# A change to a kernel

A Trainium2 kernel in raw Bass. Each change is traced through the code before it is run; then its result is given, and at the end why.

## The inputs

From the reference program:

~~~python
D_MODEL = 1024
BATCH = 1
SEQ = 256
DEPTH = 2
ROPE_THETA = 10000.0
MLA_HEADS = 8
MLA_NOPE_DIM = 64
MLA_ROPE_DIM = 32
MLA_V_DIM = 64
MLA_Q_RANK = 768
MLA_KV_RANK = 256
Q_BLOCK = 128
NSA_HEADS = 8
NSA_GROUPS = 2
NSA_HEADS_PER_GROUP = NSA_HEADS // NSA_GROUPS
NSA_HEAD_DIM = 64
CMP_BLOCK = 32
CMP_STRIDE = 16
CMP_HIDDEN = 2 * NSA_HEAD_DIM
SEL_BLOCK = 64
SEL_TOPN = 16
WINDOW = 512
NSA_Q_CHUNK = 64
FORCE_SCORE = 1e9
PEER_HEADS = 8
PEER_KEY_DIM = 128
PEER_N_KEYS = 128
PEER_N_EXPERTS = PEER_N_KEYS * PEER_N_KEYS
PEER_TOPK = 16
PEER_TOKEN_CHUNK = 128
DEEPNORM_ALPHA = (2 * DEPTH) ** 0.25
DEEPNORM_BETA = (8 * DEPTH) ** -0.25
LN_EPS = 1e-5
RMS_EPS = 1e-6
NEG_BIG = -1e30
MLA_MIX = MLA_HEADS * MLA_V_DIM
NSA_MIX = NSA_HEADS * NSA_HEAD_DIM
IN_WIDTHS = (MLA_Q_RANK, MLA_KV_RANK, MLA_ROPE_DIM, NSA_MIX,
             6 * NSA_GROUPS * NSA_HEAD_DIM, 3 * NSA_HEADS, 2 * D_MODEL)
IN_WIDTH = sum(IN_WIDTHS)
kernel_name = "hybrid_mla_nsa_peer_deepnorm"
~~~

The reference program's inputs, by name, type and shape:

~~~text
x: float32 [1, 256, 1024]
positions: int32 [1, 256]
ln_in_g: float32 [1024]
ln_in_b: float32 [1024]
w_in: float32 [2, 1024, 4408]
mla_q_norm: float32 [2, 768]
mla_w_uq: float32 [2, 768, 768]
mla_kv_norm: float32 [2, 256]
mla_w_ukv: float32 [2, 256, 1024]
nsa_cmp_k_pe: float32 [2, 32, 64]
nsa_cmp_k_w1: float32 [2, 2048, 128]
nsa_cmp_k_w2: float32 [2, 128, 64]
nsa_cmp_v_pe: float32 [2, 32, 64]
nsa_cmp_v_w1: float32 [2, 2048, 128]
nsa_cmp_v_w2: float32 [2, 128, 64]
w_branch_mla: float32 [2, 512, 1024]
w_branch_nsa: float32 [2, 512, 1024]
w_out: float32 [2, 1024, 1024]
ln1_g: float32 [2, 1024]
ln1_b: float32 [2, 1024]
peer_w_query: float32 [2, 1024, 1024]
peer_sub_keys: float32 [2, 8, 2, 128, 64]
peer_u: float32 [2, 16384, 1024]
peer_v: float32 [2, 16384, 1024]
ln2_g: float32 [2, 1024]
ln2_b: float32 [2, 1024]
~~~

## The kernel

This version passes the check below. Parts that the changes do not touch are left out, as marked.

~~~python
from contextlib import ExitStack
import numpy as np
import concourse.bass as bass
from concourse import mybir
F32 = mybir.dt.float32
F32R = mybir.dt.float32r
I32 = mybir.dt.int32
U32 = mybir.dt.uint32
BF16 = mybir.dt.bfloat16
ALU = mybir.AluOpType
ACT = mybir.ActivationFunctionType
AX = mybir.AxisListType
P = 128
SEQ, D, DEPTH = 256, 1024, 2
TT = SEQ // P
DK = D // P
HEADS = 8
NOPE, ROPE, VDIM = 64, 32, 64
# ... lines 19 to 24 left out
NKEYS, TOPK = 128, 16
# ... lines 26 to 44 left out
SLOTS = 4
# ... lines 46 to 53 left out
T_BR = T_MG + N_MG - 2
# ... lines 55 to 57 left out
FRONT = T_PQ + N_PQ
T_U = FRONT
T_V = T_U + NKEYS
# ... lines 61 to 64 left out
A_LAT, A_RMS, A_B, A_HID, A_KCVC, A_CS, A_ATT, A_BR, A_PQ, A_SCR, A_U, A_G = (
# ... lines 66 to 68 left out
O_USE = [A_ATT + ATT_ORDER.index(f"O{k}") for k in range(8)]
BR_USE = [A_ATT + ATT_ORDER.index("M0")] + [A_BR + c for c in range(N_BR - 1)]
MG_USE = [10, 11, 14, 15, 16, 18, 22, 23] + [A_ATT + ATT_ORDER.index(f"F{k}") for k in range(8)]
NACC = 222
R_RMS, R_HID, R_KCVC, R_CS, R_O, R_SCR, R_G = 0, 2, 4, 5, 7, 15, 23
# ... lines 74 to 79 stand in the diff
JB, TB = 4, 4
X_XT, X_CD, X_NQ, X_KT, X_Q, X_K, X_HT, X_PC, X_AT, X_XT2, X_PK = 0, 4, 6, 8, 10, 14, 18, 20, 24, 42, 44
NTR = 46
W_A, W_UQ, W_UKV, W_OUT, W_V = range(5)
NWIDE = 5
R_LAT, R_LN1, R_LN2 = TT, TT + 1, 2 * TT + 1
OPEN = 1
# ... lines 87 to 99 left out
def score_bank(acc, tr, wide, c, p):
    if c % 2 == 0:
        return wide[:, c // 2, 512 * p:512 * p + 512]
# ... lines 103 to 105 left out
    first = n // SLOTS * SLOTS
    return first + (0, 2, 3, 1)[n - first] if first + SLOTS - 1 in OWN else n
class First(int):
    pass
FIRST = First(0)
def width_of(n):
# ... lines 112 to 117 stand in the diff
        self.apart = apart
    def link(self, ins):
        ins.then_inc(self.sem, 1)
# ... lines 121 to 133 left out
def build(nc, t, out):
    with ExitStack() as ctx:
        def sem(name):
            return ctx.enter_context(nc.semaphore(name))
        base = 16512
        def at(name, shape, dt, offset):
            return nc.alloc_sbuf_tensor_at(name, shape, dt, offset=base + offset)
        K = 1024
        big = at("big", [P, NKEYS // JB, SEQ // TB, JB, TB], F32, 0)
# ... lines 143 to 168 left out
        nqT = at("nqT", [P, HEADS // 2, SEQ], F32, 68 * K)
        nkT = at("nkT", [P, 4, SEQ], F32, 76 * K)
        cmpT = at("cmpT", [P, 4, SEQ], F32, 80 * K)
        blk = at("blk", [P, 2, 16, GROUPS * NCMP], F32, 84 * K)
        w1 = at("w1", [P, 2, 16, P], F32, 112 * K)
        gates = at("gates", [P, 16, SEQ], F32, 88 * K)
        sq = at("sq", [P, 8, SEQ], F32, 104 * K)
        nk_tok = at("nk_tok", [P, TT, 4, 2, HD], F32, 44 * K)
        sc = at("sc", [P, 2, 4, SEQ], F32, 104 * K)
        pT = at("pT", [P, 2, 2, 512], F32, 112 * K)
        hid_n = at("hid_n", [P, 2, P], F32, 104 * K)
        pcT = at("pcT", [16, HEADS, SEQ], F32, 120 * K)
# ... lines 181 to 188 stand in the diff
        w_lo = at("w_lo", [P, SLOTS, SEQ], F32R, o + 20 * K)
        raw = at("raw", [P, SLOTS, 1024], F32, o + 24 * K)
        lo = at("lo", [P, SLOTS, 1024], F32R, o + 24 * K)
        hi = at("hi", [P, SLOTS, 1024], F32R, o + 40 * K)
# ... lines 193 to 269 left out
        acc = ctx.enter_context(nc.psum_tensor("acc", [P, 2, 512], F32))
        tr = ctx.enter_context(nc.psum_tensor("tr", [P, 2, 512], F32))
        wide = ctx.enter_context(nc.psum_tensor("wide", [P, TT, 1024], F32))
# ... lines 273 to 276 left out
        slot_free = [sem(f"slot_free{s}") for s in range(SLOTS)]
        acc_ready = sem("acc_ready")
        acc_read = [sem("acc_read0"), sem("acc_read1")]
# ... lines 280 to 293 left out
        scores_copied = sem("scores_copied")
# ... lines 295 to 323 left out
        quarter_read = sem("quarter_read")
# ... lines 325 to 336 left out
        dve_step = sem("dve_step")
        route_step = sem("route_step")
        ln_step = sem("ln_step")
# ... lines 340 to 345 stand in the diff
        table_added = sem("table_added")
        gates_loaded = [sem(f"gates_loaded{s}") for s in range(SLOTS)]
        own_gates_loaded = sem("own_gates_loaded")
# ... lines 349 to 352 left out
        def _(sp):
            for free in slot_free:
# ... lines 355 to 361 left out
            def load(l, src, first, turns, skip=0, gated=False):
                with sp.Fori(0, turns) as q:
                    for s in range(SLOTS):
                        turn = l * TURNS + (q + first // SLOTS)
                        sp.wait_ge(slot_free[s], OPEN + turn)
# ... lines 367 to 369 left out
            def load_tile(l, n, src):
                s = n % SLOTS
                sp.wait_ge(slot_free[s], OPEN + l * TURNS + n // SLOTS)
                sp.dma_start(raw[:, s], src).then_inc(loaded[s], 16)
            def load_part(l, n, width):
                s = n % SLOTS
                sp.wait_ge(slot_free[s], OPEN + l * TURNS + n // SLOTS)
                sp.dma_start(raw[:, s, :width], t["front"][l, n, :, :width]).then_inc(loaded[s], 16)
            def load_past_own(l, first):
                for n in range(first, first + SLOTS):
                    if n == first + SLOTS - 1:
                        sp.wait_ge(slot_free[SLOTS - 1], OPEN + l * TURNS + n // SLOTS)
                        sp.sem_inc(loaded[SLOTS - 1], 16)
                    load_tile(l, n, t["front"][l, n])
            for l in range(DEPTH):
# ... lines 385 to 399 left out
                for c in range(N_BR):
                    n = T_BR + c
                    sp.wait_ge(slot_free[n % SLOTS], OPEN + l * TURNS + n // SLOTS)
# ... lines 403 to 429 left out
        def _(pool):
# ... lines 431 to 456 left out
            for l in range(DEPTH):
                pool.wait_ge(slot_free[SLOTS - 1], OPEN + l * TURNS)
# ... lines 459 to 461 left out
                def load_w1(q):
                    c, part = divmod(q, 4)
                    pool.dma_start(w1[:, c, 4 * part:4 * part + 4], t["cmp_w1"][l, :, c, 4 * part:4 * part + 4]).then_inc(w1_loaded, 16)
                for q, n in enumerate((T_A + 4, T_A + 6)):
                    pool.wait_ge(slot_free[n % SLOTS], OPEN + l * TURNS + n // SLOTS + 1)
                    load_w1(q)
                for first, chunks in ((0, range(1, 6)), (6, range(7, 8))):
                    for c in chunks:
                        pool.wait_ge(sq_done, l * N_LAT + c + 1)
                        nc.gpsimd.tensor_tensor(sq[:, first], sq[:, first], sq[:, c], ALU.add).then_inc(sq_sum, 1)
# ... lines 472 to 476 left out
                for q, n in ((6, T_B), (7, T_B + 2)):
                    pool.wait_ge(slot_free[n % SLOTS], OPEN + l * TURNS + n // SLOTS + 1)
# ... lines 479 to 487 left out
                for u in range(TABLED):
                    pool.wait_ge(spots_ready, l * TABLED + u + 1)
                    for k in range(TOPK):
                        pool.indirect_dma_start(table[l], bass.IndirectOffsetOnAxis(spots[:, u, k:k + 1], 0),
                                                picks[:, 2, 0, u * TOPK + k:u * TOPK + k + 1], None,
                                                compute_op=ALU.add).then_inc(table_added, 16)
# ... lines 494 to 500 left out
                pool.wait_ge(quarter_read, l + 1)
                pool.sem_inc(apart, 1)
                differences(FIRST, 1)
                pool.wait_ge(slot_free[(T_V - 1) % SLOTS], OPEN + l * TURNS + (T_V - 1) // SLOTS + 1)
# ... lines 505 to 507 left out
                with pool.Fori(1, NG // HOTS) as i:
# ... lines 509 to 511 left out
                def times_gates(first, last):
                    with pool.Fori(first, last) as i:
                        for e in range(SLOTS):
                            c = e + AHEAD
                            s = c % SLOTS
                            pool.wait_ge(gates_loaded[s], (l * (NKEYS // SLOTS - (s == SLOTS - 1)) + (i + (c // SLOTS + 1))) * 16)
                            part = big[:, i + c // JB, :NG, c % JB]
                            nc.gpsimd.tensor_tensor(part, part, gt[:, s].rearrange("p (g t) -> p g t", t=TB),
# ... lines 520 to 525 stand in the diff
                    pool.wait_ge(w_lo_done, l * NWHOLE + 48 + 28 * r)
                    pool.dma_start(ln_par[:, r], t["ln"][l * 2 + 2, r].partition_broadcast(P)).then_inc(ln_loaded, 16)
                times_gates(19, NKEYS // SLOTS - 1)
                pool.wait_ge(own_gates_loaded, (l + 1) * 16)
                own_part = big[:, NKEYS // JB - 1, :NG, JB - 1]
                nc.gpsimd.tensor_tensor(own_part, own_part, own_gt[:].rearrange("p (g t) -> p g t", t=TB),
# ... lines 532 to 535 left out
        def _(act):
            def split_hi(l, q, s, width=1024):
                act.wait_ge(loaded[s], (l * TURNS + q + 1) * 16)
                nc.scalar.activation(hi[:, s, :width], raw[:, s, :width], ACT.Identity).then_inc(hi_done, 1)
            def split_own_hi(l, nth):
                act.wait_ge(own_loaded, (l * 2 + nth + 1) * 16)
                nc.scalar.activation(own_hi[:], own_raw[:], ACT.Identity).then_inc(hi_done, 1)
# ... lines 543 to 547 left out
            def tile_used(l, q, s):
                act.wait_ge(slot_free[s], OPEN + l * TURNS + q + 1)
            def tr_copy(l, i, dst, src):
                act.wait_ge(tr_ready, l * NTR + i + 1)
                nc.scalar.activation(dst, src, ACT.Identity).then_inc(tr_read[i % 2], 1)
# ... lines 553 to 556 left out
            nc.scalar.activation(ident_r[:], ident[:], ACT.Identity).then_inc(masks_ready, 1)
            nc.scalar.activation(causal_r[:], causal[:], ACT.Identity).then_inc(masks_ready, 1)
            for l in range(DEPTH):
                warm_up(ACT.Gelu, l * 2 + 1)
                def transposed_hi(first, tt, dst):
                    for cg in range(2):
# ... lines 563 to 568 left out
                        nc.scalar.activation(dst(2 * tt + cg), src.rearrange("p (c t) -> p c t", c=4),
                                             ACT.Identity).then_inc(tr_hi, 1)
# ... lines 571 to 585 left out
                for c in range(N_LAT):
                    tile_used(l, (T_LAT + c) // SLOTS, (T_LAT + c) % SLOTS)
                    nc.scalar.activation(sq[:, c], acc[:, c % 2, :SEQ], ACT.Square).then_inc(sq_done, 1)
# ... lines 589 to 593 left out
                def gate_copy(c, split=True):
                    n, use = MG_TILE[c], MG_USE[c]
                    tile_used(l, n // SLOTS, n % SLOTS)
                    nc.scalar.activation(gates[:, c], acc[:, use % 2, :SEQ], ACT.Identity).then_inc(acc_read[use % 2], 1)
# ... lines 598 to 613 left out
                def heads_copy(i, part, width, bank, scale=1.0):
                    act.wait_ge(tr_ready, l * NTR + i + 1)
                    nc.scalar.activation(part, tr[:width, bank].rearrange("p (h t) -> p h t", h=4), ACT.Identity,
                                         scale=scale).then_inc(tr_read[bank], 1)
# ... lines 618 to 627 left out
                nc.scalar.activation(hid_n[:nb, 0], acc[:nb, A_HID % 2, :P], ACT.Gelu).then_inc(acc_read[A_HID % 2], 1)
                act.wait_ge(acc_ready, l * NREADY + R_HID + 2)
                nc.scalar.activation(hid_n[:nb, 1], wide[:nb, 1, :P], ACT.Gelu).then_inc(hid_ready, 1)
# ... lines 631 to 643 left out
                def copy_o(oi):
                    act.wait_ge(acc_ready, l * NREADY + R_O + oi + 1)
                    tt, i = divmod(oi, 4)
                    bank = O_USE[oi] % 2
                    nc.scalar.activation(oT_hi[:, i // 2, 2 * (i % 2):2 * (i % 2) + 2, tt * P:(tt + 1) * P],
                                         acc[:, bank, :256].rearrange("p (c t) -> p c t", c=2), ACT.Identity).then_inc(o_hi, 1)
# ... lines 650 to 670 left out
                for u in range(NU + 1):
                    if u == NU - 1:
                        for c in (N_MG - 2, N_MG - 1):
                            act.wait_ge(acc_read[MG_USE[c] % 2], OPEN + l * (NACC // 2) + MG_USE[c] // 2 + 1)
# ... lines 675 to 692 left out
                for q in range(4):
                    tile_step(l, T_BR + 4 + q)
                    act.wait_ge(mix_sum, l * 4 + q + 1)
                    nc.scalar.activation(xT_hi[:, 2 * q:2 * q + 2], mix[:, q % 2, 0].rearrange("p (f t) -> p f t", f=2),
                                         ACT.Identity).then_inc(mix_hi, 1)
# ... lines 698 to 702 left out
                warm_up(ACT.Gelu, l * 2 + 2)
                with act.Fori(0, N_PQ // SLOTS) as i:
                    for e in range(SLOTS):
                        tile_used(l, (i + (T_PQ + e) // SLOTS), (T_PQ + e) % SLOTS)
                        nc.scalar.activation(pqT[:, i * SLOTS + e], acc[:, e % 2, :SEQ],
                                             ACT.Identity).then_inc(acc_read[e % 2], 1)
                        split_hi(l, (i + (T_PQ + e + AHEAD) // SLOTS), (T_PQ + e + AHEAD) % SLOTS)
                for nth, c in enumerate(SCORE_ORDER):
                    act.wait_ge(acc_ready, l * NREADY + R_SCR + 2 * nth + 1)
                    ins = nc.scalar.activation(scr[:, 4 * c:4 * c + 4, 0:P],
                                               score_bank(acc, tr, wide, c, 0).rearrange("p (u n) -> p u n", u=4), ACT.Identity)
                    if c == 1:
# ... lines 715 to 720 stand in the diff
                    nc.scalar.activation(big[:, i * 2 + e // JB, :, e % JB], acc[:, e % 2, :SEQ].rearrange("p (g t) -> p g t", t=TB),
                                         ACT.Gelu).then_inc(acc_read[e % 2], 1)
                def after_gelu(i, e):
                    n = T_U + e + AHEAD
                    split_hi(l, (i * 2 + n // SLOTS), n % SLOTS)
                def unit_gates_exp(u):
                    act.wait_ge(route_step, route_base(l, u + 1))
                    part = picks[:, 2, 0, u * TOPK:(u + 1) * TOPK]
                    nc.scalar.activation(part, part, ACT.Exp, accum_out=usum[:, u:u + 1]).then_inc(unit_exp, 1)
# ... lines 730 to 743 stand in the diff
                    nc.scalar.activation(rows_i(i, e), rows_i(i, e), ACT.Abs).then_inc(distance_done, 1)
                def one_hot(i, e):
                    act.wait_ge(distance_done, l * NG + (i * HOTS + (e + 1)))
                    nc.scalar.activation(rows_i(i, e), rows_i(i, e), ACT.Relu, bias=ones[:, 0:1],
                                         scale=-1.0).then_inc(hot_i_ready, 1)
                for e in range(8):
                    if e == 7:
# ... lines 751 to 757 stand in the diff
                    if e < 7:
                        after_gelu(NKEYS // 8 - 1, e)
                one_hot(FIRST, 1)
# ... lines 761 to 764 left out
                with act.Fori(1, NG // HOTS - 1) as i:
# ... lines 766 to 771 left out
                def split_w_half_hi(j, tt):
                    g = slice(tt * NG, (tt + 1) * NG)
                    nc.scalar.activation(w_hi[:, j, tt * P:(tt + 1) * P].rearrange("p (g t) -> p g t", t=TB), big[:, 0, g, j],
                                         ACT.Identity).then_inc(w_half_hi, 1)
# ... lines 776 to 784 left out
                def split_w_hi(i, c, s):
                    act.wait_ge(gates_applied, l * NKEYS + (i * SLOTS + (c + 1)))
                    nc.scalar.activation(w_hi[:, s].rearrange("p (g t) -> p g t", t=TB), big[:, i + c // JB, :, c % JB],
                                         ACT.Identity).then_inc(w_hi_done, 1)
                for b in range(2):
                    act.wait_ge(acc_read[b], OPEN + l * (NACC // 2) + NACC // 2)
# ... lines 791 to 805 left out
                nc.scalar.activation(own_w_hi[:].rearrange("p (g t) -> p g t", t=TB), big[:, NKEYS // JB - 1, :, JB - 1],
                                     ACT.Identity).then_inc(w_hi_done, 1)
        @block.vector
        def _(dve):
            def split_lo(l, q, s):
                dve.wait_ge(hi_done, l * NT + q * SLOTS + s + 1)
                nc.vector.tensor_tensor(lo[:, s], raw[:, s], hi[:, s].bitcast(F32), ALU.subtract).then_inc(lo_done, 1)
            def split_lo_of(l, n):
# ... lines 814 to 817 left out
                else:
                    w = slice(0, width_of(n))
                    nc.vector.tensor_tensor(lo[:, s, w], raw[:, s, w], hi[:, s, w].bitcast(F32), ALU.subtract).then_inc(lo_done, 1)
# ... lines 821 to 825 left out
            def tile_used(l, q, s):
                dve.wait_ge(slot_free[s], OPEN + l * TURNS + q + 1)
# ... lines 828 to 835 left out
            def transposed_lo(layer, nth, g):
# ... lines 837 to 840 left out
                part = (slice(None), slice(4 * cg, 4 * cg + 4), slice(tt * P, (tt + 1) * P))
                nc.vector.tensor_tensor(xT_lo[part], src.rearrange("p (c t) -> p c t", c=4), xT_hi[part].bitcast(F32),
                                        ALU.subtract).then_inc(tr_read[cg] if narrow else wide_x_read, 1)
            def normalise(tt, nth, loads, chain, meanwhile=None):
                nc.vector.tensor_scalar(var[:, tt:tt + 1], mv[:, tt, 1:2], LN_EPS, None, ALU.add).then_inc(var_ready, 1)
# ... lines 846 to 851 left out
                for c in range(2):
                    half = slice(512 * c, 512 * c + 512)
                    nc.vector.scalar_tensor_tensor(out=xs[:, tt, half], in0=xs[:, tt, half], scalar=rstd[:, tt:tt + 1],
                                                   in1=ln_par[:, 1, half], op0=ALU.mult, op1=ALU.add).then_inc(x_ready, 1)
# ... lines 856 to 870 left out
            nc.vector.tensor_scalar(ones_b[:], iota[:], 0.0, 1.0, ALU.mult, ALU.add).then_inc(whole_ready, 1)
            for l in range(DEPTH):
# ... lines 873 to 891 left out
                if l == 0:
# ... lines 893 to 907 left out
                    nc.vector.tensor_scalar(ang[:, 1], ang[:, 1], -1.0, float(np.pi / 2), ALU.mult, ALU.add).then_inc(angles_ready, 1)
# ... lines 909 to 932 left out
                def sin_products(tt):
# ... lines 934 to 939 left out
                    nc.vector.tensor_copy(v_win[:, tt], wide[:, tt, ROT * HD:]).then_inc(wide_read[tt], 1)
# ... lines 941 to 948 left out
                for c in range(N_LAT):
                    dve.wait_ge(lat_hi, l * N_LAT + c + 1)
                    nc.vector.scalar_tensor_tensor(out=cq_lo[:, c], in0=acc[:, c % 2, :SEQ], scalar=lat_g[:, c:c + 1],
                                                   in1=cq_hi[:, c].bitcast(F32), op0=ALU.mult,
                                                   op1=ALU.subtract).then_inc(acc_read[c % 2], 1)
# ... lines 954 to 965 left out
                nc.vector.tensor_scalar(var[:, 0:TT], acc[:, 0, 0:TT], 1.0 / Q_RANK, RMS_EPS, ALU.mult,
                                        ALU.add).then_inc(acc_read[0], 1)
                dve.wait_ge(acc_ready, l * NREADY + R_RMS + 2)
                st.link(nc.vector.tensor_scalar(var[:, TT:2 * TT], acc[:, 1, 0:TT], 1.0 / KV_RANK, RMS_EPS, ALU.mult, ALU.add))
                nc.vector.tensor_copy(gsum[:, 0:TT], acc[:, 1, 0:TT]).then_inc(acc_read[1], 1)
# ... lines 971 to 1001 left out
                for tt in range(TT):
                    dve.wait_ge(wide_read[tt], OPEN + l * NWIDE + W_UQ + 1)
                    part = q_tok[:, tt, :, NOPE:]
# ... lines 1005 to 1018 left out
                for tt in range(TT):
                    dve.wait_ge(acc_read[tt], OPEN + l * (NACC // 2) + (A_B + tt) // 2 + 1)
# ... lines 1021 to 1031 left out
                nc.vector.tensor_copy(vc[:NCMP], acc[:NCMP, b, 64:64 + GROUPS * HD].rearrange(
                    "p (g d) -> p g d", g=GROUPS)).then_inc(acc_read[b], 1)
# ... lines 1034 to 1036 left out
                for tt in range(TT):
                    for par in range(2):
# ... lines 1039 to 1041 left out
                        if tt == TT - 1:
                            ins.then_inc(acc_read[par], 1)
                for par in range(2):
                    dve.wait_ge(acc_read[par], OPEN + l * (NACC // 2) + A_CS // 2 + 1)
# ... lines 1046 to 1085 left out
                def output_lo(oi):
                    tt, i = divmod(oi, 4)
                    bank = O_USE[oi] % 2
                    dve.wait_ge(o_hi, l * 8 + oi + 1)
                    part = (slice(None), i // 2, slice(2 * (i % 2), 2 * (i % 2) + 2), slice(tt * P, (tt + 1) * P))
                    nc.vector.tensor_tensor(oT_lo[part], acc[:, bank, :256].rearrange("p (c t) -> p c t", c=2),
                                            oT_hi[part].bitcast(F32), ALU.subtract).then_inc(acc_read[bank], O_STEPS[oi])
                def branch_out(c, dst):
# ... lines 1094 to 1097 left out
                    nc.vector.tensor_tensor(dst.rearrange("p (f t) -> p f t", f=2), acc[:, b].rearrange("p (f t) -> p f t", f=2),
                                            gates[:, 8 * e + 2 * q:8 * e + 2 * q + 2], ALU.mult).then_inc(acc_read[b], 1)
# ... lines 1100 to 1118 left out
                def mixed_lo(q):
                    dve.wait_ge(mix_hi, l * 4 + q + 1)
                    nc.vector.tensor_tensor(xT_lo[:, 2 * q:2 * q + 2], mix[:, q % 2, 0].rearrange("p (f t) -> p f t", f=2),
                                            xT_hi[:, 2 * q:2 * q + 2].bitcast(F32), ALU.subtract).then_inc(mixed_ready, 1)
                for q in range(4):
# ... lines 1124 to 1126 left out
                    for use in (BR_USE[q], BR_USE[4 + q]):
                        dve.wait_ge(acc_read[use % 2], OPEN + l * (NACC // 2) + use // 2 + 1)
                    nc.vector.tensor_tensor(mix[:, q % 2, 0], y_mla[:, q], mix[:, q % 2, 1], ALU.add).then_inc(mix_sum, 1)
# ... lines 1130 to 1133 left out
                def add_and_norm(nth, last_tile, use, request, loads, meanwhile=None, summed=None):
                    for tt in range(TT):
# ... lines 1136 to 1139 left out
                        nc.vector.scalar_tensor_tensor(out=xs[:, tt], in0=xs[:, tt], scalar=ALPHA, in1=wide[:, tt],
                                                       op0=ALU.mult, op1=ALU.add).then_inc(wide_read[tt], 1)
# ... lines 1142 to 1156 left out
                for nth, c in enumerate(SCORE_ORDER):
# ... lines 1158 to 1160 left out
                    if c == 1:
                        ins.then_inc(acc_read[1], 2)
                    else:
                        ins.then_inc(scores_copied, 1)
                dve.wait_ge(scores_copied, l * 6 + 6)
                for b in range(2):
                    dve.wait_ge(acc_read[b], OPEN + l * (NACC // 2) + A_U // 2)
                dve.sem_inc(apart, 1)
                def route(i, turn, splits):
# ... lines 1170 to 1175 left out
                    stages = [
# ... lines 1177 to 1198 left out
                        [lambda: nc.vector.tensor_reduce(unit_places, r_eq[:], AX.X, ALU.add)],
                    ]
                    u = i - 1
                    if 0 <= u < TABLED:
                        tabled = picks[:, 2, 0, u * TOPK:(u + 1) * TOPK]
                        stages[9].append(lambda: nc.vector.reciprocal(usum[:, u:u + 1], usum[:, u:u + 1]))
                        stages[10] += [
                            lambda: nc.vector.tensor_scalar(tabled, tabled, usum[:, u:u + 1], None, ALU.mult),
                            lambda: nc.vector.scalar_tensor_tensor(
                                out=expert[:], in0=picks[:, 0, 0, u * TOPK:(u + 1) * TOPK], scalar=128.0,
                                in1=picks[:, 1, 0, u * TOPK:(u + 1) * TOPK], op0=ALU.mult, op1=ALU.add)]
                    split_after = [round((len(stages) - 1) * (e + 0.5) / len(splits)) for e in range(len(splits))]
                    for g, stage in enumerate(stages):
                        if g == 9 and 0 <= u < TABLED:
                            dve.wait_ge(unit_exp, l * TABLED + u + 1)
                        for ins in stage:
                            rt.mark(ins())
                        if g == 11 and 0 <= u < TABLED:
                            nc.vector.tensor_scalar(spots[:, u], expert[:], 128.0, token[:], ALU.mult, ALU.add).then_inc(spots_ready, 1)
                        for e in splits:
                            if split_after[e - splits[0]] == g:
# ... lines 1220 to 1229 stand in the diff
                route(NKEYS // 8 - 1, NKEYS // 8 - 2, range(4, 11))
                nc.vector.tensor_copy(gsum[:, 0:1], gsum[:, 0:1]).then_inc(best_ready, 1)
                nc.vector.tensor_copy(places_b[:], picks[:, 1, 1]).then_inc(whole_ready, 1)
                dve.wait_ge(gate_exp, l + 1)
                g = picks[:, 2, 1].rearrange("p (h k) -> p h k", k=TOPK)
                st.link(nc.vector.tensor_reduce(gsum[:, :HEADS], g, AX.X, ALU.add))
# ... lines 1236 to 1238 left out
                after_route(NKEYS // 8 - 1, 3)
                tr_copy(l, X_PK, picksT[:, 0], tr[:, X_PK % 2, :P])
                after_route(NKEYS // 8 - 1, 4)
                tr_copy(l, X_PK + 1, picksT[:, 1], tr[:, (X_PK + 1) % 2, :P])
                for e in range(5, 7):
                    after_route(NKEYS // 8 - 1, e)
# ... lines 1245 to 1247 left out
                def gated_rows(i, e):
                    dve.wait_ge(apart_j_ready, l * NG + (i * HOTS + (e + 1)))
                    nc.vector.scalar_tensor_tensor(
                        out=rows_j(i, e), in0=wide[:, e % HOTS // 2, 512 * (e % 2):512 * (e % 2) + 512].rearrange("p (t j) -> p t j", t=4),
                        scalar=0.0, in1=picksT[:, 1, bass.ds(i * (4 * HOTS) + 4 * e, 4)].unsqueeze(2).broadcast_to([P, 4, P]),
                        op0=ALU.is_equal, op1=ALU.mult).then_inc(hot_j_ready, 1)
                def times_gates(i, c, s):
                    dve.wait_ge(gates_loaded[s], (l * (NKEYS // SLOTS - (s == SLOTS - 1)) + (i + (c // SLOTS + 1))) * 16)
                    part = big[:, i + c // JB, :NG, c % JB]
                    nc.vector.tensor_tensor(part, part, gt[:, s].rearrange("p (g t) -> p g t", t=TB),
                                            ALU.mult).then_inc(gates_applied, 1)
                gated_rows(FIRST, 0)
                dve.wait_ge(quarter_read, l + 1)
                dve.sem_inc(apart, 1)
                gated_rows(FIRST, 1)
                tile_used(l, (T_V - 1) // SLOTS, (T_V - 1) % SLOTS)
                dve.sem_inc(apart, 1)
                def gate_gelu(i, e):
                    dve.wait_ge(acc_ready, l * NREADY + R_G + 1 + (i * HOTS + e))
                    part = big[:, :, bass.ds(i * HOTS + (NG + e), 1)].rearrange("p a g j t -> p (a g) j t")
                    nc.vector.tensor_tensor(part, acc[:, e % 2].rearrange("p (t a j) -> p a j t", t=TB, j=JB), part,
# ... lines 1269 to 1274 stand in the diff
                    gated_rows(FIRST, e + 2) if e < 2 else gated_rows(1, e - 2)
                    gate_gelu(0, e)
                with dve.Fori(1, NG // HOTS - 1) as i:
# ... lines 1278 to 1280 left out
                def split_w_half_lo(j, tt, nth):
                    g = slice(tt * NG, (tt + 1) * NG)
                    dve.wait_ge(w_half_hi, l * 4 + nth + 1)
                    part = w_hi[:, j, tt * P:(tt + 1) * P].bitcast(F32).rearrange("p (g t) -> p g t", t=TB)
                    nc.vector.tensor_tensor(w_lo[:, j, tt * P:(tt + 1) * P].rearrange("p (g t) -> p g t", t=TB), big[:, 0, g, j],
                                            part, ALU.subtract).then_inc(w_half_lo, 1)
# ... lines 1287 to 1293 left out
                def split_w_lo(i, c, s):
                    dve.wait_ge(w_hi_done, l * NWHOLE + (i * SLOTS + (c - 1)))
                    part = w_hi[:, s].bitcast(F32).rearrange("p (g t) -> p g t", t=TB)
                    nc.vector.tensor_tensor(w_lo[:, s].rearrange("p (g t) -> p g t", t=TB), big[:, i + c // JB, :, c % JB], part,
                                            ALU.subtract).then_inc(w_lo_done, 1)
                for b in range(2):
                    dve.wait_ge(acc_read[b], OPEN + l * (NACC // 2) + NACC // 2)
# ... lines 1301 to 1307 stand in the diff
                        n = T_V + e + AHEAD
                        split_lo(l, (i + n // SLOTS), n % SLOTS)
                        split_w_lo(i, e + AHEAD, n % SLOTS)
                for e in range(SLOTS):
# ... lines 1312 to 1317 left out
                nc.vector.tensor_tensor(own_w_lo[:].rearrange("p (g t) -> p g t", t=TB), big[:, NKEYS // JB - 1, :, JB - 1],
                                        own_w_hi[:].bitcast(F32).rearrange("p (g t) -> p g t", t=TB), ALU.subtract).then_inc(w_lo_done, 1)
# ... lines 1320 to 1324 left out
        def _(pe_):
            mm = nc.tensor.matmul
# ... lines 1327 to 1330 left out
            def tile_ready(l, q, s):
                pe_.wait_ge(lo_done, l * NT + q * SLOTS + s + 1)
            def acc_free(l, use):
                pe_.wait_ge(acc_read[use % 2], OPEN + l * (NACC // 2) + use // 2)
# ... lines 1335 to 1339 left out
            def columns_tile(s, xh, xl, bank, part=None):
                for k in range(DK):
                    c = slice(k * P, (k + 1) * P)
                    dst = acc[:, bank, :SEQ]
                    mm(dst, lo[:, s, c], xh[:, k], start=k == 0, stop=False)
                    mm(dst, hi[:, s, c], xl[:, k], start=False, stop=False)
# ... lines 1346 to 1351 stand in the diff
                for tt in tts:
                    tok = slice(tt * P, (tt + 1) * P)
                    for k, (a, w) in enumerate(((al, w_hi_part), (ah, w_lo_part), (ah, w_hi_part))):
                        for h, off in enumerate(offsets):
                            ins = mm(wide[:, tt, 512 * h:512 * h + width], a[:, tok], w[:, off:off + width],
                                     start=first and k == 0, stop=last and k == 2)
                if TT - 1 in tts:
                    ins.then_inc(slot_free[s], 1)
                elif last:
                    ins.then_inc(half_ready, 1)
            for free in (*acc_read, *tr_read, *wide_read):
# ... lines 1363 to 1365 left out
            def keep_clock(dst, n):
                for _ in range(n):
                    mm(dst, ident_r[:], causal_r[:].unsqueeze(1).broadcast_to([P, 4, P]), start=True, stop=True)
            keep_clock(acc[:, 1], 20)
            for l in range(DEPTH):
# ... lines 1371 to 1388 left out
                def first_tile(n, bank, first, nth):
# ... lines 1390 to 1400 left out
                    ins.then_inc(slot_free[s], 1)
# ... lines 1402 to 1441 left out
                for k in range(2):
                    tile_ready(l, 0, k)
                    product(k, 0, xT_hi, lo)
                    product(k, 1, xT_hi, lo).then_inc(slot_free[k], 1)
# ... lines 1446 to 1465 left out
                def latent_ready(c):
                    pe_.wait_ge(acc_read[c % 2], OPEN + l * (NACC // 2) + (A_LAT + c) // 2 + 1)
# ... lines 1468 to 1484 left out
                for q in range(N_B):
# ... lines 1486 to 1497 left out
                    ins.then_inc(slot_free[s], 1)
# ... lines 1499 to 1542 left out
                pe_.wait_ge(acc_read[A_HID % 2], OPEN + l * (NACC // 2) + A_HID // 2 + 1)
# ... lines 1544 to 1557 left out
                pe_.wait_ge(acc_read[b], OPEN + l * (NACC // 2) + A_KCVC // 2 + 1)
# ... lines 1559 to 1603 left out
                def outputs(u):
                    kind, hg, tt, oi, trs = unit(u)
                    bank = O_USE[oi] % 2
# ... lines 1607 to 1636 left out
                def branch_tile(c):
                    n, bank = T_BR + c, BR_USE[c] % 2
# ... lines 1639 to 1648 left out
                    ins.then_inc(slot_free[s], 1)
                def outputs_read(oi):
                    use = O_USE[oi]
                    pe_.wait_ge(acc_read[use % 2], OPEN + l * (NACC // 2) + use // 2 + 1)
# ... lines 1653 to 1698 left out
                def pq_tile(i, e):
                    s, q = (T_PQ + e) % SLOTS, (T_PQ + e) // SLOTS
                    pe_.wait_ge(acc_read[e % 2], OPEN + l * (NACC // 2) + (i * 2 + (A_PQ + e) // 2))
                    tile_ready(l, (i + q), s)
                    columns_tile(s, xT_hi, xT_lo, e % 2)
# ... lines 1704 to 1709 left out
                for c in SCORE_ORDER:
                    if c == 0:
                        for b in range(2):
                            pe_.wait_ge(acc_read[b], OPEN + l * (NACC // 2) + A_PQ // 2 + 2)
                    elif c == 1:
                        for b in range(2):
                            pe_.wait_ge(acc_read[b], OPEN + l * (NACC // 2) + A_SCR // 2)
                    for r in range(4):
                        for p in range(2):
                            rows = slice(p * HD, (p + 1) * HD)
                            tt, h = divmod(4 * c + r, HEADS)
                            ins = mm(score_bank(acc, tr, wide, c, p)[:, r * P:(r + 1) * P], pqT[rows, h, tt * P:(tt + 1) * P], keys[rows, h],
# ... lines 1722 to 1728 stand in the diff
                    columns_tile(s, xT_hi, xT_lo, e % 2, part)
                def apart_j(i, e, fresh):
                    dst = wide[:, e // 2, 512 * (e % 2):512 * (e % 2) + 512].rearrange("p (t j) -> p t j", t=4)
                    ins = mm(dst, places_b[:], next_b[:, bass.ds(i * (4 * HOTS) + 4 * e, 4)].unsqueeze(2).broadcast_to([P, 4, P]),
                             start=fresh, stop=not fresh, skip_group_check=True)
                    if fresh:
# ... lines 1735 to 1745 stand in the diff
                    if e == 5:
                        pe_.wait_ge(picks_ready, l + 1)
# ... lines 1748 to 1753 stand in the diff
                def gates_of(i, e):
                    pe_.wait_ge(acc_read[e % 2], OPEN + l * (NACC // 2) + (i * 2 + (A_G + e) // 2))
                    pe_.wait_ge(hot_i_ready, l * NG + (i * HOTS + (e + 1)))
                    pe_.wait_ge(hot_j_ready, l * NG + (i * HOTS + (e + 1)))
                    for r in range(4):
                        ins = mm(acc[:, e % 2, r * P:(r + 1) * P], rows_i(i, e)[:, r], rows_j(i, e)[:, r], start=True, stop=True)
# ... lines 1760 to 1766 left out
                with pe_.Fori(1, NG // HOTS - 1) as i:
# ... lines 1768 to 1770 left out
                def v_tile(i, e, first, last, tts=range(TT)):
                    s, q = (T_V + e) % SLOTS, (T_V + e) // SLOTS
                    pe_.wait_ge(w_lo_done, l * NWHOLE + (i * SLOTS + (e - 1)))
                    tile_ready(l, (i + q), s)
# ... lines 1775 to 1801 left out
def lay_out(a):
    L = DEPTH
    w_in = a["w_in"]
    def columns(w, first, width=P):
        part = w[:, first:first + width]
# ... lines 1807 to 1861 left out
~~~

## The check

Each version is built for the chip and then run in the instruction-level simulator with its race detector on. The run must end, and the outputs must be finite and agree with the reference within bounds. A version can fail by a data race, a semaphore race, a deadlock, NaN or inf, wrong values, a read of memory that it has not written, or a refusal by the build. The simulator fills memory that was never written with NaN and refuses most reads of bytes that still belong to an earlier tile.

## Change 1, to the kernel above

~~~diff
--- before.py
+++ after.py
@@ -74,6 +74,7 @@
 NG = P // 4
 NREADY = R_G + NG
 TABLED = HEADS
+SUMMED = NKEYS - 2
 BLANKS = 8
 NTABLE = TABLED * TOPK * 16
 HOTS = 4
@@ -112,6 +113,8 @@
     if T_UQ <= n < T_UQ + N_UQ:
         return HEADS * QKD
     return 2 * WB if T_B <= n < T_B + N_B else 1024
+def u_bank(acc, wide, e):
+    return acc[:, e % 2] if e % 4 < 2 else wide[:, 0, 512 * (e % 2):512 * (e % 2) + 512]
 class Steps:
     def __init__(self, eng, sem, base, per_pass, apart=None):
         self.eng, self.sem, self.base, self.per_pass, self.n = eng, sem, base, per_pass, 0
@@ -181,8 +184,8 @@
         scr = at("scr", [P, 16, 2 * NKEYS], F32, 112 * K)
         o = 128 * K
         xs = at("xs", [P, TT, D], F32, o)
-        xT_hi = at("xT_hi", [P, DK, SEQ], F32R, o + 8 * K)
-        xT_lo = at("xT_lo", [P, DK, SEQ], F32R, o + 16 * K)
+        xT = at("xT", [P, 2, DK, SEQ], F32R, o + 8 * K)
+        xT_hi, xT_lo = xT[:, 0], xT[:, 1]
         hot_i = at("hot_i", [P, HOTS, 4, P], F32, o + 8 * K)
         hot_j = at("hot_j", [P, HOTS, 4, P], F32, o + 16 * K)
         w_hi = at("w_hi", [P, SLOTS, SEQ], F32R, o + 16 * K)
@@ -340,6 +343,7 @@
         pool_step = sem("pool_step")
         warm_step = sem("warm_step")
         stored = sem("stored")
+        gelu_done = sem("gelu_done")
         table_blank = sem("table_blank")
         unit_exp = sem("unit_exp")
         spots_ready = sem("spots_ready")
@@ -520,6 +524,7 @@
                                                     ALU.mult).then_inc(gates_applied, 1)
                 for b in range(2):
                     pool.wait_ge(acc_read[b], OPEN + l * (NACC // 2) + A_G // 2)
+                pool.wait_ge(gelu_done, (l + 1) * SUMMED)
                 pool.wait_ge(gates_applied, l * NKEYS + AHEAD)
                 for r in range(2):
                     times_gates((0, 12)[r], (12, 19)[r])
@@ -715,6 +720,10 @@
                         ins.then_inc(acc_read[0], 2)
                     else:
                         ins.then_inc(scores_copied, 1)
+                def gelu_sum(i, e):
+                    act.wait_ge(acc_read[e % 2], OPEN + l * (NACC // 2) + (i * 4 + ((A_U + e) // 2 + 1)))
+                    part = big[:, i * 2 + e // JB, :, e % JB]
+                    nc.scalar.activation(part, part, ACT.Gelu).then_inc(gelu_done, 1)
                 def gelu_tile(i, e):
                     n = T_U + e
                     tile_used(l, (i * 2 + n // SLOTS), n % SLOTS)
@@ -730,14 +739,14 @@
                 after_gelu(0, 0)
                 for i in range(TABLED):
                     for e in range(8):
-                        gelu_tile(i, e)
                         if i + e > 0:
+                            gelu_sum(i, e - 1)
                             after_gelu(i, e)
                         if e == 6:
                             unit_gates_exp(i)
                 with act.Fori(TABLED, NKEYS // 8 - 1) as i:
                     for e in range(8):
-                        gelu_tile(i, e)
+                        gelu_sum(i, e - 1)
                         after_gelu(i, e)
                 def distances(i, e):
                     act.wait_ge(differences_ready, l * NG + (i * HOTS + (e + 1)))
@@ -751,7 +760,10 @@
                         distances(FIRST, 0)
                         one_hot(FIRST, 0)
                         distances(FIRST, 1)
-                    gelu_tile(NKEYS // 8 - 1, e)
+                    if e < 7:
+                        gelu_sum(NKEYS // 8 - 1, e - 1)
+                    if e >= 6:
+                        gelu_tile(NKEYS // 8 - 1, e)
                     if e == 3:
                         act.wait_ge(best_ready, l + 1)
                         nc.scalar.activation(picks[:, 2, 1], picks[:, 2, 1], ACT.Exp).then_inc(gate_exp, 1)
@@ -1220,10 +1232,18 @@
                                 after_route(turn, e)
                         rt.settle()
                     rt.end()
-                def after_route(i, e):
+                def u_sum(i, e):
+                    n = T_U + e
+                    tile_used(l, (i * 2 + n // SLOTS), n % SLOTS)
+                    halves = u_bank(acc, wide, e).rearrange("p (h g t) -> p h g t", h=2, t=TB)
+                    nc.vector.tensor_tensor(big[:, i * 2 + e // JB, :, e % JB], halves[:, 0], halves[:, 1],
+                                            ALU.add).then_inc(acc_read[e % 2], 1)
+                def after_route(i, e, summed=True):
+                    if summed:
+                        u_sum(i, e - 1)
                     n = T_U + e + AHEAD
                     split_lo(l, (i * 2 + n // SLOTS), n % SLOTS)
-                after_route(0, 0)
+                after_route(0, 0, False)
                 route(0, 0, (1, 2, 3))
                 for i in range(NKEYS // 8 - 2):
                     route(i + 1, i, range(4, 12))
@@ -1269,6 +1289,7 @@
                                             ALU.mult).then_inc(acc_read[e % 2], 1)
                 for b in range(2):
                     dve.wait_ge(acc_read[b], OPEN + l * (NACC // 2) + A_G // 2)
+                dve.wait_ge(gelu_done, (l + 1) * SUMMED)
                 for c in range(2):
                     times_gates(0, c, c)
                 for e in range(HOTS):
@@ -1301,7 +1322,7 @@
                 for j in range(2):
                     split_w_half_lo(j, 1, 2 + j)
                 times_gates(0, 2, 2)
-                after_route(NKEYS // 8 - 1, 7)
+                after_route(NKEYS // 8 - 1, 7, False)
                 split_w_lo(0, 2, 2)
                 with dve.Fori(0, NKEYS // SLOTS - 2) as i:
                     for e in range(SLOTS):
@@ -1346,6 +1367,15 @@
                     ins = mm(dst, hi[:, s, c], xh[:, k], start=False, stop=k == DK - 1)
                     if part is not None and k == 3:
                         ins.then_inc(part, 1)
+                ins.then_inc(slot_free[s], 1)
+            def summed_tile(s, bank, part=None):
+                for k in range(DK):
+                    c = slice(k * P, (k + 1) * P)
+                    if k < DK - 1:
+                        mm(bank, hi[:, s, c], xT[:, :, k], start=k == 0, stop=False)
+                    ins = mm(bank[:, :SEQ], lo[:, s, c], xT_hi[:, k], start=False, stop=False)
+                    if k == DK - 1:
+                        ins = mm(bank, hi[:, s, c], xT[:, :, k], start=False, stop=True)
                 ins.then_inc(slot_free[s], 1)
             def rows_tile(s, ah, al, first, last, width, offsets, tts=range(TT), hi_lo=None):
                 w_hi_part, w_lo_part = hi_lo if hi_lo is not None else (hi[:, s], lo[:, s])
@@ -1722,7 +1752,12 @@
                                      start=True, stop=True)
                             if r == 3:
                                 ins.then_inc(acc_ready, 1)
-                def u_tile(i, e, part=None):
+                def u_tile(i, e, uses_between):
+                    s, q = (T_U + e) % SLOTS, (T_U + e) // SLOTS
+                    pe_.wait_ge(acc_read[e % 2], OPEN + l * (NACC // 2) + (i * 4 + ((A_U + e) // 2 - uses_between)))
+                    tile_ready(l, (i * 2 + q), s)
+                    summed_tile(s, u_bank(acc, wide, e))
+                def whole_tile(i, e, part=None):
                     s, q = (T_U + e) % SLOTS, (T_U + e) // SLOTS
                     pe_.wait_ge(acc_read[e % 2], OPEN + l * (NACC // 2) + (i * 4 + (A_U + e) // 2))
                     tile_ready(l, (i * 2 + q), s)
@@ -1735,11 +1770,18 @@
                         ins = mm(dst, ones_b[0:1], minus_iota[0:1].unsqueeze(1).broadcast_to([1, 4, P]),
                                  start=False, stop=True, skip_group_check=True)
                     ins.then_inc(apart_j_ready, 1)
-                with pe_.Fori(0, NKEYS // 8 - 1) as i:
+                for e in range(8):
+                    if e == 2:
+                        pe_.wait_ge(scores_copied, l * 6 + 6)
+                    u_tile(0, e, 0 if e < 2 else 1)
+                with pe_.Fori(1, NKEYS // 8 - 1) as i:
                     for e in range(8):
-                        u_tile(i, e)
+                        u_tile(i, e, 1)
                 for e in range(8):
-                    u_tile(NKEYS // 8 - 1, e, quarter_read if e == 7 else None)
+                    if e < 6:
+                        u_tile(NKEYS // 8 - 1, e, 1)
+                    else:
+                        whole_tile(NKEYS // 8 - 1, e, quarter_read if e == 7 else None)
                     if e == 4:
                         pe_.wait_ge(best_ready, l + 1)
                         transpose_heads(X_PK, [picks[:, 0, 1]], P)
@@ -1748,6 +1790,8 @@
                         transpose_heads(X_PK + 1, [picks[:, 2, 1]], P)
                     if e == 6:
                         pe_.wait_ge(whole_ready, 4 + l + 1)
+                        for b in range(2):
+                            pe_.wait_ge(acc_read[b], OPEN + l * (NACC // 2) + (A_U + NKEYS - 4) // 2)
                         wide_free(l, W_V)
                         for q in range(HOTS):
                             apart_j(0, q, True)
~~~

### Trace

1. Hunks in order.
 - Constants: `SUMMED = NKEYS - 2` = 126.
 - `u_bank`: tiles with e%4 of 0 or 1 use acc[0] or acc[1]; 2 or 3 use the two halves of wide[:, 0].
 - SBUF: `xT` [P, 2, 8, 256] at o+8K; `xT_hi` and `xT_lo` become its slices.
 - New semaphore `gelu_done`.
 - Pool waits for `gelu_done` before `times_gates`.
 - ACT: new `gelu_sum`, in place on `big`; the loops run it one tile behind, and only (15,6) and (15,7) keep `gelu_tile`.
 - DVE: `u_sum` adds two PSUM halves into `big` and increments `acc_read`; it is called inside `after_route`. A `gelu_done` wait is added, and the last `after_route` passes False.
 - PE: `summed_tile`; `u_tile` with `uses_between`; `whole_tile`; a `scores_copied` wait; an `acc_read` wait before `apart_j`.

2. SBUF layout. One half of `xT` is 8·256·4 = 8192 bytes, so xT[:, 0] is at o+8K and xT[:, 1] at o+16K, the old addresses. The total is unchanged. The halves are still written through the names `xT_hi` and `xT_lo`, which cover the same bytes that `xT[:, :, k]` reads. Closed.

3. Matmuls of `summed_tile`. `mm(bank, hi, xT[:, :, k], start=k == 0)` streams 2·256 = 512 columns, one bank of fp32. A 3-D moving operand against a 2-D output of 512 already appears in `keep_clock`. At k=0 the full bank is started, so its bits are set before `bank[:, :SEQ]` accumulates with start=False. The last instruction covers 512 columns with stop=True. Half 0 holds hi·xh + lo·xh and half 1 holds hi·xl, whose sum is the old value. The arithmetic closes.

4. Is `u_sum` legal on its engine? `nc.vector.tensor_tensor(big[...], halves[:, 0], halves[:, 1], ALU.add)` takes both tensor inputs from PSUM. The Trainium skill (PSUM page) says that a VectorE instruction may take at most one tensor input from PSUM; given two, the chip reads the second as zeros and reports no error. The hi·xl term would then be lost. This is a real fault, but whether the build refuses it is not shown. It stays open as a refusal or a small numerical loss.

5. PE bank reuse. Tile e reuses the bank of tile e-4, and tile e-2 shares its parity semaphore.
 - Turn 0, e=0 and 1: `uses_between` 0 waits for every earlier use.
 - Turn 0, e=2 and 3: wide[:, 0] held scores of c=0. `pe_.wait_ge(scores_copied, l * 6 + 6)` covers both readers of each of the three groups not counted on `acc_read`.
 - Turn 0, e=4: the wait is (A_U+4)//2 - 1, so tile 0 has been read.
 - Turn 7, e=0: 28 + A_U//2 - 1 covers tile 52, the previous user of acc[0].
 - Turn 15, e=6: `whole_tile` waits without the reduction, so tile 124 has been read.
 
 Before `apart_j`, (A_U + 124)//2 on both parities covers tiles 122 and 123, the last users of wide[:, 0]. PE bank reuse closes.

6. Coverage of `u_sum`. `after_route(0, 0, False)` does none. Splits 1 to 3 do tiles 0 to 2. `route(i + 1, i, range(4, 12))` does 8i+3 to 8i+10: 3 to 10 for i=0 and 107 to 114 for i=13. `route(15, 14, range(4, 11))` does e-1 = 3 to 9 on turn 14, tiles 115 to 121. `after_route(15, 3)` to `after_route(15, 6)` do 122 to 125. The count is 126, equal to SUMMED.

7. Coverage of `gelu_sum`. Turns 0 to 7 do tiles 0 to 62; the Fori over 8 to 14 does 63 to 118. Its e=0 case has index -1, giving block i*2 - 1, j = 3, parity 1, which is tile 8i-1. Turn 15 does 119 to 125 over e = 0 to 6. The total is 126 per layer, so `(l + 1) * SUMMED` is reachable in count.

8. Data ordering through `big`. `u_sum` increments `acc_read` after its write, and `gelu_sum` waits for exactly that count. The later DVE `times_gates` and `gate_gelu`, and Pool's `times_gates`, come after the `gelu_done` wait. Tiles 126 and 127 are covered by the A_G//2 waits. ACT's increment for tile 126 follows `gelu_sum(15, 4)`, which waited for tile 124, so the change of incrementing engine on `acc_read[0]` is ordered. The same holds for parity 1 through `gelu_sum(15, 5)`. No race is found here.

9. Steady-state dependency between ACT and DVE. DVE's `after_route(i, e)` runs `u_sum` of e-1, then `split_lo` of e+AHEAD, which waits for `hi_done`. ACT runs `gelu_sum` of e-1, then `split_hi` of e+AHEAD. The add precedes the split on DVE, so ACT is released first and then releases DVE. The first trip: ACT's `after_gelu(0, 0)` precedes everything and matches `after_route(0, 0, False)`. No cycle in the ordinary turns.

10. The last turn has another exchange, `best_ready` against `gate_exp`. Could the delayed Gelu place ACT behind work that DVE does only after `gate_exp`? DVE's printed order is:
 - `route(15, 14, range(4, 11))`, whose last add is `u_sum(14, 9)`, tile 121;
 - the copy that increments `best_ready`, then the `places_b` copy;
 - `dve.wait_ge(gate_exp, l + 1)`;
 - the gate reduction;
 - `after_route(15, 3)`, which begins with `u_sum(15, 2)`, tile 122.
 
 ACT's order in the last loop at e=3 is `gelu_sum(15, 2)` first, then `act.wait_ge(best_ready, l + 1)`, then the Exp that increments `gate_exp`.

11. Counts for layer 0, relative to OPEN + A_U//2. `gelu_sum(15, 2)` waits on `acc_read[0]` for 60 + 1 + 1 = 62. Even tiles 0 to 120 give 61 increments. The 62nd comes from tile 122, whose only incrementer is `u_sum(15, 2)`. DVE is stopped at `gate_exp` with 61 given. ACT is stopped at 61 of 62 and cannot reach Exp. Each waits for the other.

12. Can anything else supply the missing count? Tile 126's increment is ACT's own, later in its queue. PE never increments `acc_read` during the U tiles. PE itself goes on to e=4 and stops at its own `best_ready` and `picks_ready` waits or the following ones, adding nothing. Before the change ACT ran `gelu_tile(15, 3)`, which needed only PE's `slot_free`, so this cycle is new. The left-out DVE lines that lie after the `gate_exp` wait cannot run. ACT's queue is strict FIFO, so Exp cannot pass the blocked Gelu. The cycle holds on every schedule, already in layer 0.

13. Weighing. The two-PSUM operand of step 4 breaks a hardware rule, but its consequence at build time is not established, and as wrong values it would show only at the end of a run. The ACT/DVE cycle is certain from printed lines and stops the run in the first layer, before any output. The forecast is a deadlock: ACT in `gelu_sum(15, 2)` against DVE in the `gate_exp` wait. The main alternative is a build refusal of `u_sum`.

Verdict before the run: it deadlocks (chance of passing: 3 in 100).

### Result

The version was refused by the build.

~~~text
AssertionError: tensor_tensor: in0 and in1 cannot both be in PSUM; an instruction reads at most one non-scalar input from PSUM (copy one to SBUF first)
  line 1247, in _: route(0, 0, (1, 2, 3))
  line 1232, in route: after_route(turn, e)
  line 1243, in after_route: u_sum(i, e - 1)
  line 1239, in u_sum: nc.vector.tensor_tensor(big[:, i * 2 + e // JB, :, e % JB], halves[:, 0], halves[:, 1],
~~~

## Trying a fix

Step 4 found this: `in0` and `in1` of the message are `halves[:, 0]` and `halves[:, 1]` in `u_sum`, at line 1239. A one-input `tensor_reduce` over the halves cures it. The deadlock of steps 10 to 12 is mended too, by placing the Exp before `gelu_sum`.

~~~diff
--- before.py
+++ after.py
@@ -761,11 +761,11 @@
                         one_hot(FIRST, 0)
                         distances(FIRST, 1)
+                    if e == 3:
+                        act.wait_ge(best_ready, l + 1)
+                        nc.scalar.activation(picks[:, 2, 1], picks[:, 2, 1], ACT.Exp).then_inc(gate_exp, 1)
                     if e < 7:
                         gelu_sum(NKEYS // 8 - 1, e - 1)
                     if e >= 6:
                         gelu_tile(NKEYS // 8 - 1, e)
-                    if e == 3:
-                        act.wait_ge(best_ready, l + 1)
-                        nc.scalar.activation(picks[:, 2, 1], picks[:, 2, 1], ACT.Exp).then_inc(gate_exp, 1)
                     if e < 7:
                         after_gelu(NKEYS // 8 - 1, e)
@@ -1236,6 +1236,6 @@
                     n = T_U + e
                     tile_used(l, (i * 2 + n // SLOTS), n % SLOTS)
-                    halves = u_bank(acc, wide, e).rearrange("p (h g t) -> p h g t", h=2, t=TB)
-                    nc.vector.tensor_tensor(big[:, i * 2 + e // JB, :, e % JB], halves[:, 0], halves[:, 1],
+                    halves = u_bank(acc, wide, e).rearrange("p (h g t) -> p g t h", h=2, t=TB)
+                    nc.vector.tensor_reduce(big[:, i * 2 + e // JB, :, e % JB], halves, AX.X,
                                             ALU.add).then_inc(acc_read[e % 2], 1)
                 def after_route(i, e, summed=True):
~~~

The reduction reads one PSUM view, 64 by 4 by 2, and writes the same 64 by 4 block, with one increment per tile as before. Exp now needs only `best_ready`, so DVE passes `gate_exp` and supplies tile 122. Remaining risks are the three-dimensional reduce view, the partial-bank accumulation in `summed_tile`, and left-out lines of `route` that decide whether split 6 precedes stage 9. These look smaller than the chance of passing. Chance of passing: 70 in 100.

The patched version passed the check.

The run confirms that the build accepts the one-input `tensor_reduce` and that outputs and ordering hold in the simulator; the patched version was not run on a chip. The patch cures the fault and keeps the 512-column product and the sum on VectorE. Its only other difference is that the Exp now stands ahead of `gelu_sum(15, 2)`. That moved block was not tested alone, so the deadlock it removes was never run.

## Why change 1 failed

The operand check decides: a VectorE instruction may read one tensor from PSUM, a limit that the PSUM page of the Trainium skill also states. `u_bank` returns only views of `acc` and `wide`, both from `nc.psum_tensor`, so every call of `u_sum` breaks it; tiles 126 and 127 make no such call. Before the change these tiles needed no VectorE addition: in `gelu_tile` ScalarE read the one finished sum in `acc[:, e % 2]`.

On a chip. The build refuses this version, so no program exists and nothing reaches a chip.

The trace in hindsight. Step 4 found the operand pair and the rule, then left it "open as a refusal or a small numerical loss". Step 13 ranked it below the deadlock because "its consequence at build time is not established". The operands are checked as the instruction is built, before any semaphore has a value, so `u_sum(0, 0)` came ahead of any hang.

The cycle of steps 10 to 12 recounts correctly, but no run showed it. Step 12 is wrong in one detail: `best_ready` does not stop PE, since DVE increments it before its `gate_exp` wait. The cycle stands all the same, because PE adds nothing to `acc_read`. The patched version does not have it: at `e == 3` ACT runs the Exp first, and what ACT has done by then asks for no tile beyond 121, which DVE adds before `best_ready`.

To carry over. When a change gives a VectorE instruction two tensor inputs, pointer scalars and the MATCH_VALUE_LOAD pairs that the PSUM page exempts aside, trace both to their allocation; if both are in PSUM, forecast the build's refusal ahead of any deadlock, since operands are checked before anything executes.
